# A change to a kernel

A Trainium2 kernel in raw Bass. Each change is traced through the code before it is run; then its result is given, and at the end why.

## The inputs

From the reference program:

~~~python
D_MODEL = 2048
BATCH = 1
SEQ = 256
DEPTH = 1
CHUNK = 64
D_MIX = D_MODEL
NORM_EPS = 1e-6
DSA_WIDTH = D_MIX // 2
DSA_HEAD_DIM = 128
DSA_HEADS = DSA_WIDTH // DSA_HEAD_DIM
IDX_HEADS = 16
IDX_DIM = 64
TOPK_MAX = 256
ROPE_THETA = 10000.0
RWKV_WIDTH = D_MIX - DSA_WIDTH
RWKV_HEAD_DIM = 64
RWKV_HEADS = RWKV_WIDTH // RWKV_HEAD_DIM
DECAY_LORA = 64
AICL_LORA = 64
GATE_LORA = 160
GN_EPS = 64e-5
N_GROUPS = 4
EXPERTS_PER_GROUP = 4
N_EXPERTS = N_GROUPS * EXPERTS_PER_GROUP
TOP_K_IN_GROUP = 2
D_EXPERT = 512
DSA_SPLITS = (DSA_WIDTH, DSA_WIDTH, DSA_WIDTH, IDX_HEADS * IDX_DIM, IDX_DIM, IDX_HEADS)
RWKV_SPLITS = (RWKV_WIDTH, DECAY_LORA, RWKV_WIDTH, RWKV_WIDTH, AICL_LORA, GATE_LORA)
DSA_COLS = sum(DSA_SPLITS)
RWKV_COLS = sum(RWKV_SPLITS)
IN_COLS = DSA_COLS + RWKV_COLS
A_HEADS = 8
A_EXPAND = 128
A_HEAD_V = 128
A_WIDTH = A_HEADS * A_EXPAND
A_CHUNK = 16
B_GROUPS = ((128, 1), (512, 4), (2048, 16))
B_HEADS_PER_GROUP = 4
B_HEAD_DIM = 64
C_WIDTH = 768
def setup_inputs(seed=0):
    out = dict(first_inputs(seed))
    for name, value in second_inputs(seed + 1).items():
        if name != "x":
            out[name + "_2"] = value
    return out
def setup_inputs(seed=0):
    import zlib
    import numpy as np
    out = dict(_drawn_inputs(seed))
    spreads = {}
    factors = {'q_gain': 7.277,
     'k_gain': 8.0,
     'k_k': 22.336,
     'k_a': 3.0,
     'ln_x_w': 6.824,
     'ln_x_b': 26.91,
     'b_route_group': 8.0,
     'b_route_expert': 29.315,
     'rel_bias_2': 49.662,
     'mix_norm_pre_2': 5.194,
     'mix_norm_post_2': 86.251,
     'b_gate_2': 37.926,
     'hgrn_norm_w_2': 53.989,
     'conv_b_2': 64.0,
     'conv_ln_g_2': 200.0,
     'conv_ln_b_2': 200.0,
     'mlp_norm_pre_2': 21.656,
     'mlp_norm_post_2': 88.651,
     'g_ffn': 4.797}
    for name, (base, spread) in spreads.items():
        noise = np.random.default_rng([zlib.crc32(name.encode()), seed]).standard_normal(out[name].shape)
        drawn = base * np.exp(spread * noise) if base else spread * noise
        out[name] = __import__('jax').numpy.asarray(drawn.astype(out[name].dtype))
    for name, factor in factors.items():
        out[name] = (out[name] * factor).astype(out[name].dtype)
    return out
~~~

## The kernel

This version passes the check below. Parts that the changes do not touch are left out, as marked.

~~~python
from contextlib import ExitStack
import numpy as np
import concourse.bass as bass
from concourse import mybir
F32 = mybir.dt.float32
F32R = mybir.dt.float32r
U32 = mybir.dt.uint32
ALU = mybir.AluOpType
ACT = mybir.ActivationFunctionType
AX = mybir.AxisListType
P = 128
D = 2048
S = 256
T = S // P
KT = D // P
RING = 8
FEW = 4
KC = 4
# ... lines 19 to 21 left out
IH, ID = 16, 64
AW = NH * HD
RH, RN = 16, 64
TOPK = 64
QCH = 64
LW, LA, LG = 64, 64, 160
DSA_COLS = 3 * AW + IH * ID + ID + IH
RW_COLS = 3 * AW + LW + LA + LG
IN1 = DSA_COLS + RW_COLS
W1 = IN1 // 24
NG, EPG = 4, 4
NE = NG * EPG
FE = 512
SLICES = 16
GH, GK = 8, 128
GW = GH * GK
BH, BD = 12, 64
# ... lines 39 to 66 left out
        block = u // (2 * h) == w // (2 * h)
# ... lines 68 to 77 left out
    half = width // 2
    inv = np.float32(10000.0) ** (-np.arange(half, dtype=np.float32) * np.float32(2.0 / width))
    ang = (np.arange(S, dtype=np.float32)[:, None] * inv[None, :]).astype(np.float32)
    both = np.stack([np.cos(ang.astype(np.float64)), np.sin(ang.astype(np.float64))])
# ... lines 82 to 97 left out
COL = {}
# ... lines 99 to 103 left out
MAIN = COL["rw_ident"][0]
RW0, HG0, RT0 = COL["rw_ident"][0], COL["hg_diag"][0], COL["rt_ahead"][0]
def over(ap, axis, n):
    a = ap.unsqueeze(axis)
    shape = list(a.shape)
    shape[axis] = n
    return a.broadcast_to(shape)
class Steps:
    def __init__(self, engine, sem):
        self.engine, self.sem, self.n = engine, sem, 0
    def __call__(self, ins):
        self.n += 1
        ins.then_inc(self.sem, 1)
        self.engine.wait_ge(self.sem, self.n)
        return ins
class Ring:
    def __init__(self, nc, sem, buf):
        self.buf = buf
        self.full = [sem(f"slot{i}_full") for i in range(RING)]
        self.free = [sem(f"slot{i}_free") for i in range(RING)]
        self.loads, self.uses = [0] * RING, [0] * RING
    def packed(self, cols, slots):
        flat = self.buf[:].rearrange("p s k n -> p (s k n)")
        return flat[:, 0:slots * KC * cols].rearrange("p (s k n) -> p s k n", s=slots, n=cols)
    def load(self, sp, slot, src, k, cols=NB, view=None):
        sp.wait_ge(self.free[slot], k)
        dst = (self.buf if view is None else view)[:, slot, :, 0:cols]
        sp.dma_start(dst, src).then_inc(self.full[slot], 16)
    def first(self, sp, src, slots=RING, begin=0, view=None):
        for j in range(begin, slots):
            ap = src(0, j)
            self.load(sp, j, ap, self.loads[j] + 1, ap.shape[-1], view)
            self.loads[j] += 1
    def rest(self, sp, src, iters, body, slots=RING, beside=lambda i, j: None):
# ... lines 138 to 149 left out
    def done(self, engine, j, i, body, slots=RING):
        engine.wait_ge(self.free[j % slots], i * (body // slots) + (self.uses[j % slots] + j // slots + 2))
# ... lines 152 to 154 left out
class Split:
    HALF = KC // 2
    def __init__(self, stage, ring, act, body, ready=None, slots=RING, width=NB, view=None, align=512):
        self.view = ring.buf if view is None else view
        self.ring, self.act, self.body, self.nc = ring, act, body, stage.chip.nc
        self.ready, self.slots = ready is not None, slots
        self.w = [stage.sb(f"w_{n}", [P, 4, self.HALF, width], F32R, align) for n in ("hi", "lo")]
        self.a = ready if self.ready else [stage.sb(f"a_{n}", [P, KT, S], F32R, align) for n in ("hi", "lo")]
        self.hi_done, self.lo_done, self.half_used, self.act_hi, self.act_lo = (
            stage.sem(n) for n in ("hi_done", "lo_done", "half_used", "act_hi", "act_lo"))
# ... lines 165 to 167 left out
    def begin_scalar(self, sc, cols=lambda j: NB):
        for q in range(4):
            ks = slice(q * KC, (q + 1) * KC)
            self.nc.scalar.copy(self.a[0][:, ks], self.act[:, ks]).then_inc(self.act_hi, 1)
            if q < 2:
                self.hi(sc, q, 0, cols(q))
    def begin_vector(self, ve, cols=lambda j: NB):
        for q in range(4):
            ks = slice(q * KC, (q + 1) * KC)
            ve.wait_ge(self.act_hi, q + 1)
            self.nc.vector.tensor_tensor(self.a[1][:, ks], self.act[:, ks], self.a[0][:, ks].bitcast(F32),
                                         ALU.subtract).then_inc(self.act_lo, 1)
            if q < 2:
                self.lo(ve, q, 0, cols(q))
    def begin_tensor(self, pe):
        pe.sem_inc(self.half_used, 2)
    def part_hi(self, q):
        ks = slice(q * KC, (q + 1) * KC)
        self.nc.scalar.copy(self.a[0][:, ks], self.act[:, ks]).then_inc(self.act_hi, 1)
    def part_lo(self, ve, q):
        ks = slice(q * KC, (q + 1) * KC)
        ve.wait_ge(self.act_hi, q + 1)
        self.nc.vector.tensor_tensor(self.a[1][:, ks], self.act[:, ks], self.a[0][:, ks].bitcast(F32),
                                     ALU.subtract).then_inc(self.act_lo, 1)
    def chunks(self, make, engine, i, first, last, cols=lambda j: NB):
# ... lines 193 to 198 left out
    def done(self, engine, j, i=0):
# ... lines 200 to 202 left out
    def hi_half(self, sc, j, half, i, cols=NB):
        ring, slot = self.ring, j % self.slots
# ... lines 205 to 210 left out
        self.nc.scalar.copy(self.w[0][:, self._half(j, half), :, 0:cols],
                            self.view[:, slot, ks, 0:cols]).then_inc(self.hi_done, 1)
    def hi(self, sc, j, i, cols=NB):
        for half in range(2):
            self.hi_half(sc, j, half, i, cols)
    def lo_half(self, ve, j, half, i, cols=NB):
        ve.wait_ge(self.hi_done, self._halves(j, half, i))
        ks, q = slice(half * self.HALF, (half + 1) * self.HALF), self._half(j, half)
        self.nc.vector.tensor_tensor(self.w[1][:, q, :, 0:cols], self.view[:, j % self.slots, ks, 0:cols],
                                     self.w[0][:, q, :, 0:cols].bitcast(F32), ALU.subtract).then_inc(self.lo_done, 1)
    def lo(self, ve, j, i, cols=NB):
        for half in range(2):
            self.lo_half(ve, j, half, i, cols)
    def use_half(self, pe, j, half, out, parts, k0, first, last, cols=NB, tiles=T, i=0):
# ... lines 225 to 234 left out
        mm.then_inc(self.half_used if half == 0 else self.ring.free[j % self.slots], 1)
    def use(self, pe, j, i, out, parts, k0, first, last, cols=NB, tiles=T):
        if not self.ready:
            pe.wait_ge(self.act_lo, k0 // KC + 1)
        for half in range(2):
# ... lines 240 to 246 left out
def inverse_root(nc, step, x, y, tmp, asked, rooted):
    step.engine.sem_inc(asked, 1)
    step.engine.wait_ge(rooted, 1)
    step(nc.vector.reciprocal(y, y))
    step(nc.vector.tensor_tensor(tmp, y, y, ALU.mult))
    step(nc.vector.tensor_tensor(tmp, tmp, x, ALU.mult))
    step(nc.vector.tensor_scalar(tmp, tmp, -0.5, 1.5, ALU.mult, ALU.add))
    step(nc.vector.tensor_tensor(y, y, tmp, ALU.mult))
def root(nc, x, y, asked, rooted):
    nc.scalar.wait_ge(asked, 1)
    nc.scalar.activation(y, x, ACT.Sqrt).then_inc(rooted, 1)
class Chip:
    def __init__(self, nc, ctx, dram):
        self.nc, self.dram = nc, dram
        self.psum = ctx.enter_context(nc.psum_tensor("psum", [P, 8, 512], F32))
        self.const = ctx.enter_context(nc.sbuf_tensor("const", [P, MAIN], F32))
        self.ring = Ring(nc, lambda n: ctx.enter_context(nc.semaphore(n)),
                         ctx.enter_context(nc.sbuf_tensor("ring", [P, RING, KC, NB], F32)))
        self.cols = ctx.enter_context(nc.sbuf_tensor("cols", [P, P], F32))
        self.warm = ctx.enter_context(nc.sbuf_tensor("warm", [P, 1], F32))
    def c(self, name):
        at, n = COL[name]
        return self.const[:, at:at + n]
    def warm_root(self):
        self.nc.scalar.activation(self.warm[:], self.c("ones")[:, 0:1], ACT.Sqrt)
class Stage:
    def __init__(self, chip, name):
        self.chip, self.name, self.ctx, self.sems = chip, name, ExitStack(), []
    def __enter__(self):
        return self
    def __exit__(self, *error):
        if error[0] is None:
            for sem in self.sems:
                self.chip.nc.gpsimd.sem_clear(sem)
                self.chip.nc.release_semaphore(sem)
        return self.ctx.__exit__(*error)
    def sb(self, name, shape, dt=F32, align=32):
        return self.ctx.enter_context(self.chip.nc.sbuf_tensor(f"{self.name}_{name}", shape, dt, align_bytes=align))
    def sem(self, name):
        self.sems.append(self.chip.nc.alloc_semaphore(f"{self.name}_{name}"))
# ... lines 287 to 292 stand in the diff
               ("conv_b_2", CT), ("conv_ln_g_2", CT), ("conv_ln_b_2", CT), ("hgrn_lb_logits_2", GH)):
# ... lines 294 to 338 stand in the diff
        self.mean, self.rs, self.tmp = (st.sb(f"n_{n}", [P, T]) for n in ("mean", "rs", "tmp"))
        self.dve, self.asked, self.rooted, self.scaled, self.turned, self.left, self.left2 = (
            st.sem(f"n_{n}") for n in ("dve", "asked", "rooted", "scaled", "turned", "left", "left2"))
        self.groups = KT // 2
    def bank(self, g):
        return self.chip.psum[:, 2 + g % 6]
    def root(self):
        root(self.chip.nc, self.mean[:], self.rs[:], self.asked, self.rooted)
    def factors(self, ve):
        nc, step = self.chip.nc, Steps(ve, self.dve)
        step(nc.vector.tensor_reduce(self.mean[:], self.sums, AX.X, ALU.add))
        step(nc.vector.tensor_scalar(self.mean[:], self.mean[:], 1.0 / D, 1e-6, ALU.mult, ALU.add))
        inverse_root(nc, step, self.mean[:], self.rs[:], self.tmp[:], self.asked, self.rooted)
    def scale(self, q):
        at = slice(q * NB, (q + 1) * NB)
        for t in range(T):
            ins = self.chip.nc.vector.tensor_scalar(self.y[:, t, at], self.x[:, t, at], self.rs[:, t:t + 1], None, ALU.mult)
            ins.then_inc(self.scaled, 1)
    def tensor(self, pe):
        nc = self.chip.nc
        for g in range(self.groups):
            pe.wait_ge(self.scaled, T * (g // 2 + 1))
            if g >= 6:
                pe.wait_ge((self.left, self.left2)[g % 2], (g - 6) // 2 + 1)
            turn(nc, pe, self.bank(g), self.chip.c("ident"),
                 [self.y[:, t, k * P:(k + 1) * P] for k in (2 * g, 2 * g + 1) for t in range(T)], self.turned)
    def leave_scalar(self, sc, q):
        g = 2 * q
        sc.wait_ge(self.turned, g + 1)
        for k in (2 * g, 2 * g + 1):
            ins = self.chip.nc.scalar.activation(self.out[:, k], self.bank(g)[:, k % 2 * S:(k % 2 + 1) * S], ACT.Identity,
                                                 scale=self.gain[:, k:k + 1],
# ... lines 371 to 380 left out
    def parts_hi(self, sc, split):
        self.leave_scalar(sc, 0)
        for q in range(KC):
            if q + 1 < KC:
                self.leave_scalar(sc, q + 1)
            sc.wait_ge(self.left, q + 1)
            sc.wait_ge(self.left2, q + 1)
            split.part_hi(q)
    def parts_lo(self, ve, split, first, second):
        self.leave_vector(ve, 0)
        first()
        for q in range(KC):
            if q + 1 < KC:
                self.leave_vector(ve, q + 1)
            split.part_lo(ve, q)
            if q == 0:
                second()
class Modulation:
    def __init__(self, chip, ctx):
        nc = chip.nc
        self.chip, self.used, self.loaded, self.left, self.start = chip, 0, 0, 0, 0
        self.row = ctx.enter_context(nc.sbuf_tensor("ada_row", [P, NB], F32))
        self.copied, self.stored = (ctx.enter_context(nc.semaphore(f"ada_{n}")) for n in ("copied", "stored"))
        at = CC["c_2"][0]
        self.c = lambda k: chip.cols[:, at + k:at + k + 1].broadcast_to([P, 32])
        self.bank = lambda part: chip.psum[:, 7]
# ... lines 407 to 411 left out
    def spares(self, st, tiles, totals, conditioned):
        self.tiles, self.totals, self.conditioned = tiles, totals, conditioned
        self.filled = [st.sem(f"filled{n}") for n in range(3)]
        self.spent, self.summed = st.sem("spent"), st.sem("summed")
# ... lines 416 to 418 left out
        part, half = divmod(group, 2)
# ... lines 420 to 422 left out
    def spare_sync(self, sp):
        w = self.chip.dram["w_ada_2"][0]
        for u in range(self.units):
# ... lines 426 to 430 left out
            sp.dma_start(self.tiles[u % 3], w[k * P:(k + 1) * P, at:at + D // 2]).then_inc(self.filled[u % 3], 16)
    def spare_vector(self, ve):
        nc, at = self.chip.nc, CC["c_2"][0]
        for u in range(self.units):
# ... lines 435 to 437 left out
            if u == 0:
                ve.wait_ge(self.conditioned, 1)
            if k == 0 and group >= 2:
                ve.wait_ge(self.summed, group - 1)
# ... lines 442 to 448 left out
    def spare_tensor(self, pe):
        nc = self.chip.nc
        for group in range(self.units // KT):
            part, half = divmod(group, 2)
            yield self.spare_tick(group * KT + KT - 1) + 4
            if half == 0 and part:
                pe.wait_ge(self.copied, part)
# ... lines 456 to 460 left out
            mm.then_inc(self.summed, 1)
    def spare_scalar(self, sc):
        for part in range(self.SPARE // KT):
            yield self.spare_tick(part * 2 * KT + 2 * KT - 1) + 6
            sc.wait_ge(self.summed, 2 * part + 2)
# ... lines 466 to 469 left out
        ring = self.chip.ring
# ... lines 471 to 473 left out
        ring, n = self.chip.ring, (upto - self.start) // RING
        ring.loads, ring.uses = [x + n - 1 for x in self.loads], [x + n for x in self.uses]
    def load(self, sp, upto):
        for j in range(self.loaded, upto):
            self.chip.ring.load(sp, j % RING, self.source(0, 0), self.loads[j % RING] + (j - self.start) // RING)
            self.loaded += 1
    def use(self, pe, n):
        ring, nc = self.chip.ring, self.chip.nc
        for j in range(self.used, self.used + n):
            part, k = divmod(j, KT)
            if k == 0 and part:
                pe.wait_ge(self.copied, part)
            pe.wait_ge(ring.full[j % RING], 16 * (self.uses[j % RING] + (j - self.start) // RING + 1))
            self.product(pe, j, ring.buf[:, j % RING]).then_inc(ring.free[j % RING], 1)
# ... lines 488 to 509 left out
def rwkv(chip, mixT, x1, vt, bonus, ada):
    nc, d, bank = chip.nc, chip.dram, chip.psum
# ... lines 512 to 519 left out
    half = lambda i: slice(H * i, H * i + H)
    heads = lambda a: a.rearrange("p t (h c) -> p t h c", h=RH)
    with Stage(chip, "rw") as st:
# ... lines 523 to 528 left out
        norm, stat, newton = (st.sb(n, [P, T, RH]) for n in ("norm", "stat", "newton"))
# ... lines 530 to 537 left out
        rows = pool_[:, 7168:7168 + 3 * AW].rearrange("p (j n) -> p j n", j=3)
# ... lines 539 to 541 left out
        tmp = rk = y
# ... lines 543 to 550 left out
        X, Av, v, v_prev, Ga, mu_v = part(0), part(0), part(2), part(3), part(3), flat(state[:])
# ... lines 552 to 554 left out
        slot = lambda a, t, hp, q: a[:, ((t * 2 + hp) * Q + q) * H:((t * 2 + hp) * Q + q + 1) * H]
# ... lines 556 to 567 left out
        at = lambda r0, a, n: d["proj1"][r0:r0 + S, DSA_COLS + a:DSA_COLS + a + n].rearrange("(t p) n -> p t n", p=P)
# ... lines 569 to 768 left out
                        mm = nc.tensor.transpose(bank[0:n, j, t * P:(t + 1) * P], cur[:, t, at_:at_ + n], chip.c("ident"))
# ... lines 770 to 966 left out
    nc, d, ring, bank = chip.nc, chip.dram, chip.ring, chip.psum
# ... lines 968 to 972 left out
    pair = lambda b: slice((b % 2) * T, (b % 2) * T + T)
# ... lines 974 to 977 left out
        split = Split(st, ring, mixT, body, slots=FEW)
        lnr = st.sb("lnr", [P, 2, AW])
        norm, stat, newton = (st.sb(n, [P, T, RH]) for n in ("norm", "stat", "newton"))
        x_in, left, rows_in, dve, centred, squared, asked, rooted, ready, turned, moved = (
            st.sem(n) for n in ("x_in", "left", "rows_in", "dve", "centred", "squared", "asked", "rooted", "ready",
                                "turned", "moved"))
# ... lines 984 to 1098 left out
CAP, AT = (0, P, 86, 64), (0, 0, P, P + 86)
# ... lines 1100 to 1104 left out
    def __init__(self, chip, st):
        self.d = chip.dram
        self.w, self.b = st.sb("w", [P, KT, NG + NE]), st.sb("b", [P, NG + NE])
        self.masks = st.sb("masks", [P, NCONST - RT0])
        self.w_in, self.b_in, self.masks_in = (st.sem(n) for n in ("w_in", "b_in", "masks_in"))
    def load(self, sp):
        w, b, d = self.w, self.b, self.d
        sp.dma_start(w[:, :, 0:NG], d["w_route_group"][0].rearrange("(k p) n -> p k n", p=P)).then_inc(self.w_in, 16)
        sp.dma_start(w[:, :, NG:], d["w_route_expert"][0].rearrange("(k p) n -> p k n", p=P)).then_inc(self.w_in, 16)
        sp.dma_start(b[:, 0:NG], row(d["b_route_group"])).then_inc(self.b_in, 16)
        sp.dma_start(b[:, NG:], row(d["b_route_expert"])).then_inc(self.b_in, 16)
        sp.dma_start(self.masks[:], d["consts"][:, RT0:NCONST]).then_inc(self.masks_in, 16)
def normed_parts(chip, name, x, y, parts, gain, ada, inputs):
    nc, bank = chip.nc, chip.psum
    with Stage(chip, name) as st:
        mean, scale, tmp = st.sb("mean", [P, T]), st.sb("scale", [P, T]), st.sb("tmp", [P, T])
        summed, dve, asked, rooted, scaled, turned, hi_made, lo_made = (
            st.sem(n) for n in ("summed", "dve", "asked", "rooted", "scaled", "turned", "hi_made", "lo_made"))
        groups = KT // 2
        src = lambda k: bank[:, k // 2 % 4, k % 2 * S:(k % 2 + 1) * S]
        with nc.Block() as block:
            @block.sync
            def _(sp):
                inputs.load(sp)
                ada.load(sp, 80)
# ... lines 1130 to 1165 left out
class Routing:
    def __init__(self, ctx, nc):
        sb = lambda n, s, dt=F32, align=32: ctx.enter_context(nc.sbuf_tensor(f"rt_{n}", s, dt, align_bytes=align))
        self.order = sb("order", [P, NG], mybir.dt.int32)
        self.share, self.slot_share = sb("share", [P, T, EPG]), sb("slot_share", [P, NG, EPG])
        self.parts = [sb(f"a_{n}", [P, KT, S], F32R, ALIGN) for n in ("hi", "lo")]
        self.slot_parts = sb("s", [P, KT, T * PITCH], F32R)
# ... lines 1173 to 1176 left out
        at = group[ROUNDS[s][0]] * EPG + ROUNDS[s][1]
# ... lines 1178 to 1180 left out
    nc, d, bank = chip.nc, chip.dram, chip.psum
# ... lines 1182 to 1191 left out
        tmp = st.sb("tmp", [P, T, NG, EPG])
        size, rank, of = st.sb("size", [P, NG]), st.sb("rank", [P, NG]), st.sb("of", [P, NG, NG])
        place, mine, where = st.sb("place", [P, T]), st.sb("mine", [P, T]), st.sb("where", [P, T, NG])
        ahead, orders = st.sb("ahead", [P, T, NG]), st.sb("orders", [P, NG])
# ... lines 1196 to 1211 left out
            def _(sp):
                sp.wait_ge(ordered, 1)
                chip.ring.first(sp, expert_chunk(sp, rt, source))
# ... lines 1215 to 1384 left out
    both = "U0 t U1 d0 U2 d1 U3 d2 d3 U4 u0 U5 u1 U6 u2 U7 u3 u4 T u5 D0 u6 D1 u7 D2 D3"
# ... lines 1386 to 1395 left out
    nc, ring, bank, d = chip.nc, chip.ring, chip.psum, chip.dram
# ... lines 1397 to 1399 left out
    tiles = lambda s: T if rank(s) == 0 else 1
    rows = lambda s: P if rank(s) == 0 else CAP[rank(s)]
    both = lambda s: rank(s) == BOTH
    wide = lambda s: T * rows(s) if both(s) else rows(s)
    half = CAP[BOTH]
# ... lines 1405 to 1411 left out
        split = Split(st, ring, None, body, ready=rt.parts, align=ALIGN)
# ... lines 1413 to 1417 left out
        act_done, he_done, turned, heT_hi, heT_lo, added, placed, returned = (
            st.sem(n) for n in ("act_done", "he_done", "turned", "heT_hi", "heT_lo", "added", "placed", "returned"))
# ... lines 1420 to 1436 left out
            def _(sp):
                chunk = expert_chunk(sp, rt, source)
                sp.wait_ge(ada.stored, 16 * 5)
                sp.dma_start(mod_rows, d["mod"][0:1, 0:5 * D].rearrange("a (r p) -> (a r) p", p=P)).then_inc(mod_in, 16)
                sp.dma_start(mod_bias, d["b_ada_2"][:, 0:5 * D].rearrange("a (r p) -> (a r) p", p=P)).then_inc(mod_in, 16)
                ring.rest(sp, chunk, 1, body)
                ring.first(sp, next_weights, FEW)
# ... lines 1444 to 1644 left out
    nc, ring, bank, d = chip.nc, chip.ring, chip.psum, chip.dram
# ... lines 1646 to 1652 left out
    pair = lambda b: 4 if b % 2 == 0 else 6
    base = lambda e: n_up + e * one
    at = lambda i, e, step, first: i * (per * step) + (e * step + first)
    with Stage(chip, "mlp") as st:
        split = Split(st, ring, act, body, slots=FEW)
        spare = ring.buf[:, FEW:].rearrange("p s k n -> p s (k n)")
        tiles, total = (spare[:, 0], spare[:, 1]), spare[:, 2]
# ... lines 1660 to 1662 left out
        norm = Normed(chip, st, x, out, n_sums[:], act, gain, shift)
        r_ss, r_rs, r_nt = (st.sb(n, [P, T]) for n in ("r_ss", "r_rs", "r_nt"))
        r_dve, r_asked, r_rooted, r_summed, n_summed, cleared = (
            st.sem(n) for n in ("r_dve", "r_asked", "r_rooted", "r_summed", "n_summed", "cleared"))
# ... lines 1667 to 1669 left out
        act_done, he_done, turned, heT_hi, heT_lo, added = (
            st.sem(n) for n in ("act_done", "he_done", "turned", "heT_hi", "heT_lo", "added"))
        weight, squares, warm = st.sb("weight", [P, D]), st.sb("squares", [P, T, D // NB]), st.sb("warm", [P, 1])
        ss, rs, nt = (st.sb(n, [P, T]) for n in ("ss", "rs", "nt"))
        rows_in, dve, squared, asked, rooted, summed, stored = (
            st.sem(n) for n in ("rows_in", "dve", "squared", "asked", "rooted", "summed", "stored"))
# ... lines 1676 to 1723 left out
                def step(i, e):
                    up(i, base(e))
                    down(i, e, base(e) + n_up)
                    pe.wait_ge(added, at(i, e, 4, 4))
                    turn_he(i, e)
# ... lines 1729 to 1765 left out
                def step(i, e):
                    turned_hi(i, e)
                    hi(i, base(e), 2, 6)
                    f(i, e, base(e) + 3)
                    hi(i, base(e), 6, one + 2)
# ... lines 1771 to 1815 left out
                def step(i, e):
                    turned_lo(i, e)
                    lo(i, base(e), 2, n_up + 2)
                    f(i, e)
                    for b in range(4):
                        lo(i, base(e), n_up + 2 + b, n_up + 3 + b)
                        add(i, e, b, base(e) + n_up + b)
# ... lines 1823 to 1872 left out
def turn(nc, pe, bank, ident, src, turned):
    for q, x in enumerate(src):
        mm = nc.tensor.transpose(bank[:, q * P:(q + 1) * P], x, ident)
    mm.then_inc(turned, 1)
# ... lines 1877 to 1879 left out
    def __init__(self, *parts):
        self.now, self.parts = 0, [[part, next(part)] for part in parts]
# ... lines 1882 to 1887 left out
        while any(due is not None for _, due in self.parts):
            self()
class Rooms:
    def __init__(self, chip, st):
        self.slots = chip.ring.buf[:, FEW:].rearrange("p s k n -> p (s k n)")
        self.work = None
        self.tab, self.most, self.total = st.sb("tab", [BUCKETS + 1, BH]), st.sb("most", [P, 2, 1]), st.sb("total", [P, 2, 1])
# ... lines 1895 to 1902 left out
        self.chip = chip
# ... lines 1904 to 1928 left out
        nc, step = self.chip.nc, Steps(ve, self.dve)
# ... lines 1930 to 1943 left out
        self.chip, self.start, self.stored = chip, start, stored
# ... lines 1945 to 1949 left out
        self.mean, self.var, self.rs, self.nt = (rooms.slot(2, n * S, S) for n in range(4))
# ... lines 1951 to 1965 left out
        for x, at in ((self.a, self.C0), (self.g, self.C0 + CW)):
            sp.dma_start(x, d["proj2"][:, at:at + CW].rearrange("(t p) n -> p t n", p=P)).then_inc(self.ag_in, 16)
    def tensor(self, pe, bias):
        chip, nc, bank = self.chip, self.chip.nc, self.chip.psum
# ... lines 1970 to 1989 left out
        nc, bank = self.chip.nc, self.chip.psum
# ... lines 1991 to 2005 left out
        nc, bank, acc, step = self.chip.nc, self.chip.psum, self.acc, Steps(ve, self.dve)
# ... lines 2007 to 2423 left out
class Merge:
    def __init__(self, chip, st, rooms, yT, part, post):
# ... lines 2426 to 2443 left out
def second_mixers(chip, x1, yT, gain, shift, sums, squares, weights, next_weights):
# ... lines 2445 to 2448 left out
    rows = d["proj2"].rearrange("(t p) (b n) -> b p t n", p=P, n=W2)
    pair = lambda n: slice(n % 2 * T, n % 2 * T + T)
    of_span = lambda b: slice(2 * b, 2 * b + T)
    with Stage(chip, "mx") as st:
        split = Split(st, ring, yT, body, slots=FEW)
        norm = Normed(chip, st, x1, chip.ring.buf[:, FEW:FEW + T].rearrange("p t k n -> p t (k n)"), sums[:], yT, gain, shift)
        braw, bias2, ones2 = st.sb("braw", [33, NB]), st.sb("bias2", [33, NB], F32R), st.sb("ones2", [33, P], F32R)
        rooms, early = Rooms(chip, st), ExitStack()
        out = early.enter_context(nc.sbuf_tensor("mx_out", [P, 2, T, NB], F32))
        n_work = 3 * KC * NB + RT0 - HG0 + GK + 4 * GH + 3 * T * GH
        rooms.work = early.enter_context(nc.sbuf_tensor("mx_work", [P, n_work], F32))
        evicted, b_in, b_hi, b_lo, b_used = (st.sem(n) for n in ("evicted", "b_in", "b_hi", "b_lo", "b_used"))
# ... lines 2461 to 2470 left out
        items = len(da.items)
        with nc.Block() as block:
# ... lines 2473 to 2510 left out
            def _(pe):
# ... lines 2512 to 2526 left out
                def product(j, i, q, half):
                    k = RANGES[q] * KC + half * split.HALF
                    b = next(b for b, (lo, hi) in enumerate(SPANS) if lo <= k < hi)
                    first, last = k == (0, GH, 12)[b], k == (GH - 2, GH, 10)[b]
# ... lines 2531 to 2575 left out
            def _(sc):
# ... lines 2577 to 2591 left out
                def square(b):
                    for t in range(T):
                        sc.wait_ge(mg.left, T * b + t + 1)
                        if b or t:
                            sc.wait_ge(mg.squared, T * b + t)
                        nc.scalar.activation(mg.junk[:], bank[:, of_span(b % 3).start + t], ACT.Square,
                                             accum_out=squares[:, t, b:b + 1]).then_inc(mg.squared, 1)
# ... lines 2599 to 2707 left out
class SparseAttention:
    A, B, C, E = 46, 68, 104, 156
    def __init__(self, chip, st, pool, lent, qkT, mixT, in_dram):
        self.chip, self.mixT, self.in_dram = chip, mixT, in_dram
        rows = lambda a, n: a.rearrange("p (t n) -> p t n", n=n)
# ... lines 2713 to 2773 left out
    def turn(self, pe, g):
        src, _ = self.turn_of(g)
        if g >= 3:
            pe.wait_ge(self.left, g - 2 if g <= IH // 4 else g - 1)
        turn(self.chip.nc, pe, self.chip.psum[:, 4 + g % 3], self.chip.c("ident"),
             [x[:, t, at:at + P] for x, t, at in src], self.turned)
    def tensor(self, pe):
# ... lines 2781 to 2792 left out
        for t in range(T):
            for h2 in range(IH // 2):
# ... lines 2795 to 2799 left out
                for j in range(2):
                    lo = j * ID
# ... lines 2802 to 2850 left out
    def scalar(self, sc):
# ... lines 2852 to 2873 left out
        for a in range(2):
            for t in range(T):
                for h in range(NH):
# ... lines 2877 to 2884 left out
                    nc.scalar.activation(self.junk[:, t, at], self.qk[:, a, t, at], ACT.Square,
                                         accum_out=self.ss[:, a, t, h:h + 1]).then_inc(self.squared, 1)
# ... lines 2887 to 2895 left out
        for m in range(len(self.pairs) + 2):
# ... lines 2897 to 2903 left out
            if m < len(self.pairs):
# ... lines 2905 to 2908 left out
                for j in range(2):
                    nc.scalar.activation(self.prob[:, m % 4, j, 0:keys(t)], self.logit[:, m % 4, j, 0:keys(t)], ACT.Exp,
                                         bias=self.most[:, m % 4, j:j + 1],
                                         accum_out=self.total[:, m % 4, j:j + 1]).then_inc(self.expd, 1)
            if 1 <= m <= len(self.pairs):
# ... lines 2914 to 2919 left out
                nc.scalar.copy(dst, src).then_inc(self.pt_left, 1)
# ... lines 2921 to 2936 left out
    def vector(self, ve):
# ... lines 2938 to 2940 left out
        tmp, w = self.tmp, self.w
# ... lines 2942 to 2955 left out
        ve.sem_inc(self.ready, 1)
# ... lines 2957 to 2969 left out
        def admit(t):
            for c in range(2):
                lo, adm = c * QCH, (2 * t + c + 1) * QCH
# ... lines 2973 to 2999 left out
        ve.wait_ge(self.rows_in, 64)
        for a in range(2):
# ... lines 3002 to 3013 left out
            ve.sem_inc(self.ready, 1)
        for m in range(len(self.pairs) + 1):
# ... lines 3016 to 3023 left out
            if m < len(self.pairs):
# ... lines 3025 to 3031 left out
                                                    ALU.mult, ALU.add))
                nc.vector.tensor_reduce(self.most[:, m % 4], x, AX.X, ALU.max, negate=True).then_inc(self.masked, 1)
BLOCKS1 = [9, 10, 11, 12, 13] + list(range(9)) + list(range(14, 24))
def first_stream(chip, pool, sums, qkT, actT, gain, weights, dst, first_row, ada):
    nc, ring, d, bank = chip.nc, chip.ring, chip.dram, chip.psum
    blocks = len(BLOCKS1)
    body = blocks * KC
    rows = dst[first_row:first_row + S].rearrange("(t p) (b n) -> b p t n", p=P, n=W1)
    pair = lambda n: slice(n % 2 * T, n % 2 * T + T)
    tiles = lambda a: a.rearrange("p (t n) -> p t n", t=T)
# ... lines 3042 to 3048 stand in the diff
        def in_dram(engine, n):
            for q in range(2):
                engine.wait_ge(stored[q], 16 * ((n + 1 - q) // 2))
        da = SparseAttention(chip, st, pool, flat[:, FEW * KC * NB:], qkT, actT, in_dram)
        free, totals = flat[:, FEW * KC * W1:FEW * KC * NB], st.sb("totals", [P, 2, D // 2])
        ada.spares(st, [free[:, n * (D // 2):(n + 1) * (D // 2)] for n in range(3)], [totals[:, n] for n in range(2)],
                   conditioned)
        with nc.Block() as block:
# ... lines 3057 to 3064 stand in the diff
                    if m < body:
                        ring.load(sp, m % FEW, weights(0, m), ring.loads[m % FEW] + m // FEW, W1, split.view)
                    tick()
                tick.rest()
                for n in range(FEW):
                    ring.loads[n] += body // FEW - 1
                    split.done(sp, body - FEW + n)
                sp.wait_ge(ada.spent, ada.units)
# ... lines 3073 to 3083 stand in the diff
                        if c == half == 0 and n >= 2:
                            pe.wait_ge(evicted, n - 1)
                        if n == 0 and half == 0:
                            pe.wait_ge(split.act_lo, c + 1)
                        split.use_half(pe, j, half, lambda t: bank[:, pair(n).start + t, 0:W1], split.parts, c * KC,
                                       c == half == 0, c == KC - 1 and half == 1, W1)
                        tick()
                tick.rest()
            @block.scalar
            def _(sc):
                tick = Ticks(da.scalar(sc), ada.spare_scalar(sc))
# ... lines 3095 to 3106 stand in the diff
                        if j + 2 < body:
# ... lines 3108 to 3132 stand in the diff
        ada.spared()
def load_order(d):
    win, wout = weight_blocks(d["w_in"][0], W1), weight_blocks(d["w_out"][0], NB)
    gate = d["w_e_gate"][0].rearrange("e (c k p) n -> e c p k n", p=P, k=KC)
    up = d["w_e_up"][0].rearrange("e (c k p) n -> e c p k n", p=P, k=KC)
    down = d["w_e_down"][0].rearrange("e (k p) (b n) -> e b p k n", p=P, n=NB)
    def staggered(i, j, n_up, per):
        one = n_up + KC
        m, q = i * per + (j - n_up) // one, (j - n_up) % one
        if isinstance(i, int) and m < 0:
            return True, 0, j
# ... lines 3144 to 3162 left out
    return {
        "win": lambda i, j: win[BLOCKS1[j // KC], j % KC],
        "wout": lambda i, j: chunk_of(wout, j // KC, j % KC),
        "moe": expert,
        "stream": stream,
        "mlp": mlp,
    }
def program(nc, d):
    src = load_order(d)
    with ExitStack() as ctx:
        chip = Chip(nc, ctx, d)
        gain = lambda n: chip.cols[:, CC[n][0]:CC[n][0] + KT]
        actT = ctx.enter_context(nc.sbuf_tensor("actT", [P, KT, S], F32))
# ... lines 3176 to 3183 stand in the diff
            vt, bonus = st.sb("vt", [P, T * AW]), st.sb("bonus", [P, T, RH])
            rwkv(chip, actT, x1, vt, bonus, ada)
            mix_output(chip, actT, x1, vt, bonus, ada, src["wout"], ada.source)
        ada.begin()
        modc = ctx.enter_context(nc.sbuf_tensor("modc", [P, 6 * KT], F32))
        squares = ctx.enter_context(nc.sbuf_tensor("squares", [P, T, D // NB], F32))
        with ExitStack() as moe:
            rt = Routing(moe, nc)
            y = actT[:].rearrange("p (t k) s -> p t (k s)", t=T)
            with Stage(chip, "rin") as rin:
                inputs = RouteInputs(chip, rin)
                normed_parts(chip, "norm_ffn", x1, y, rt.parts, gain("g_ffn"), ada, inputs)
                he, sums = y[:, 0, 0:T * FE].rearrange("p (t n) -> p t n", t=T), y[:, 1]
                back = y[:, 0, T * FE:T * FE + (NG - 1) * S].rearrange("p (r s) -> p r s", s=S)
                ada.end(80)
                route(chip, y, rt, back, gain("g_ffn"), ada, inputs, src["moe"])
            experts(chip, x1, rt, back, he, sums, ada, y[:, 0, D - 2 * P:], modc, squares, src["moe"], src["stream"])
        with ExitStack() as second:
            part = lambda j: modc[:, j * KT:(j + 1) * KT]
            squares2 = second.enter_context(nc.sbuf_tensor("squares2", [P, T, D // NB], F32))
            second_mixers(chip, x1, actT, part(1), part(0), squares, squares2, src["stream"], src["mlp"])
            h2T = second.enter_context(nc.sbuf_tensor("h2T", [P, KT, S], F32))
            y2 = actT[:].rearrange("p (t k) s -> p t (k s)", t=T)
            feed_forward(chip, h2T, y2, src["mlp"], 2, x1, squares2, part(4), part(3), 5, "mlp_norm_post_2")
_INS = ["x", "g_mix", "w_in", "rwkv_shift_mix", "q_gain", "k_gain", "w0", "w_decay_up", "a0", "w_aicl_up",
# ... lines 3209 to 3214 left out
def declare(nc, arrays):
# ... lines 3216 to 3219 left out
    d["proj2"] = nc.dram_tensor("proj2", (S, IN2), F32, kind="Internal").ap()
    d["bias_rows"] = nc.dram_tensor("bias_rows", (BH, P, BVEC), F32, kind="Internal").ap()
# ... lines 3222 to 3239 left out
~~~

## The check

Each version is built for the chip and then run in the instruction-level simulator with its race detector on. The run must end, and the outputs must be finite and agree with the reference within bounds. A version can fail by a data race, a semaphore race, a deadlock, NaN or inf, wrong values, a read of memory that it has not written, or a refusal by the build. The simulator fills memory that was never written with NaN and refuses most reads of bytes that still belong to an earlier tile. The race detector takes semaphore waits and drains, with what follows from them, as order. Queue order serves between TensorE's matmuls and transposes, except in the row-tile case below; on another engine it does not order a compute instruction's write after an earlier compute instruction's read, whatever the distance. It also counts as data races, when nothing orders them, two engines on one PSUM bank and 32-partition quadrant, reads included; two matmuls from different row tiles of one tiling mode into one bank and quadrant; and two Pool instructions in which different Q7 cores both read or both write the same 16 partitions, the cores being counted from each operand's start partition. A wait on an engine's compute instruction covers its earlier compute instructions. Most reads of SBUF or PSUM bytes last written under another tensor's name are refused, padding included.

## Change 1, to the kernel above

~~~diff
--- before.py
+++ after.py
@@ -287,6 +287,90 @@
         return self.sems[-1]
     def steps(self, engine, name):
         return Steps(engine, self.sem(name))
+class RawRows:
+    BANKS = 5
+    def __init__(self, chip, st, x, squares, sums, zero, split, gain):
+        self.chip, self.x, self.squares, self.sums, self.zero, self.split, self.gain = chip, x, squares, sums, zero, split, gain
+        self.rows = st.sb("raw_rows", [P, P])
+        self.mean, self.rs, self.tmp = (st.sb(f"raw_{n}", [P, T]) for n in ("mean", "rs", "tmp"))
+        (self.loaded, self.gain_in, self.rows_in, self.turned, self.copied, self.cleared, self.x_turned, self.summed,
+         self.dve, self.asked, self.rooted, self.factored) = (st.sem(f"raw_{n}") for n in (
+             "loaded", "gain_in", "rows_in", "turned", "copied", "cleared", "x_turned", "summed", "dve", "asked",
+             "rooted", "factored"))
+        self.x_in = [st.sem(f"raw_x_in{t}") for t in range(T)]
+        self.par = chip.psum[:, 7, 0:NPAR]
+        self.early = CC["g_mix"][1]
+    def src(self, k):
+        return self.chip.psum[:, 2 + k // 2 % self.BANKS, k % 2 * S:(k % 2 + 1) * S]
+    def sync(self, sp):
+        src = self.chip.dram["x"][0].rearrange("(t p) n -> t p n", p=P)
+        for t in range(T):
+            sp.dma_start(self.x[:, t], src[t]).then_inc(self.x_in[t], 16)
+    def pool(self, po):
+        self.chip.nc.gpsimd.memset(self.zero, 0.0).then_inc(self.cleared, 1)
+    def load(self, sc):
+        d = self.chip.dram
+        sc.dma_start(self.chip.const[:], d["consts"][:, 0:MAIN]).then_inc(self.loaded, 16)
+        for name, (at, n) in CC.items():
+            src = d[name]
+            if name == "conv_b_2" or len(src.shape) == 2:
+                src = src.rearrange("a (r p) -> (a r) p", p=P)
+            sc.dma_start(self.rows[at:at + n, :], src).then_inc(self.gain_in if name == "g_mix" else self.rows_in, 16)
+        sc.wait_ge(self.loaded, 16)
+        self.chip.warm_root()
+    def tensor(self, pe):
+        nc, ident = self.chip.nc, self.chip.c("ident")
+        pe.wait_ge(self.loaded, 16)
+        pe.wait_ge(self.gain_in, 16)
+        nc.tensor.transpose(self.par[:, 0:self.early], self.rows[0:self.early, :],
+                            ident[0:self.early, 0:self.early]).then_inc(self.turned, 1)
+        for t in range(T):
+            pe.wait_ge(self.x_in[t], 16)
+        for g in range(KT // 2):
+            if g >= self.BANKS:
+                pe.wait_ge(self.split.act_lo, (g - self.BANKS) // 2 + 1)
+            turn(nc, pe, self.chip.psum[:, 2 + g % self.BANKS], ident,
+                 [self.x[:, t, k * P:(k + 1) * P] for k in (2 * g, 2 * g + 1) for t in range(T)], self.x_turned)
+            if g == self.BANKS - 1:
+                pe.wait_ge(self.rows_in, 16 * (len(CC) - 1))
+                pe.wait_ge(self.copied, 1)
+                nc.tensor.transpose(self.par, self.rows[0:NPAR, :], ident[0:NPAR, 0:NPAR]).then_inc(self.turned, 1)
+    def part_hi(self, sc, q):
+        if q == 0:
+            sc.wait_ge(self.copied, 1)
+        for k in range(q * KC, (q + 1) * KC):
+            if k % 2 == 0:
+                sc.wait_ge(self.x_turned, k // 2 + 1)
+            ins = self.chip.nc.scalar.activation(self.split.a[0][:, k], self.src(k), ACT.Identity,
+                                                 scale=self.gain[:, k:k + 1])
+            if k % 2 == 1:
+                ins.then_inc(self.split.act_hi, 1)
+    def part_lo(self, ve, q):
+        for k in range(q * KC, (q + 1) * KC):
+            if k % 2 == 0:
+                ve.wait_ge(self.split.act_hi, k // 2 + 1)
+            ins = self.chip.nc.vector.scalar_tensor_tensor(self.split.a[1][:, k], self.src(k), self.gain[:, k:k + 1],
+                                                           self.split.a[0][:, k].bitcast(F32), ALU.mult, ALU.subtract)
+        ins.then_inc(self.split.act_lo, 1)
+    def gains(self, ve):
+        ve.wait_ge(self.turned, 1)
+        self.chip.nc.vector.tensor_copy(self.chip.cols[:, 0:self.early], self.par[:, 0:self.early]).then_inc(self.copied, 1)
+    def columns(self, ve):
+        ve.wait_ge(self.turned, 2)
+        self.chip.nc.vector.tensor_copy(self.chip.cols[:, self.early:NPAR], self.par[:, self.early:]).then_inc(self.copied, 1)
+    def square(self, sc):
+        for t in range(T):
+            self.chip.nc.scalar.activation(self.squares[:, t], self.x[:, t], ACT.Square,
+                                           accum_out=self.sums[:, t]).then_inc(self.summed, 1)
+    def root(self):
+        root(self.chip.nc, self.mean[:], self.rs[:], self.asked, self.rooted)
+    def factors(self, ve):
+        nc, step = self.chip.nc, Steps(ve, self.dve)
+        ve.wait_ge(self.summed, T)
+        step(nc.vector.tensor_reduce(self.mean[:], self.sums, AX.X, ALU.add))
+        step(nc.vector.tensor_scalar(self.mean[:], self.mean[:], 1.0 / D, 1e-6, ALU.mult, ALU.add))
+        inverse_root(nc, step, self.mean[:], self.rs[:], self.tmp[:], self.asked, self.rooted)
+        ve.sem_inc(self.factored, 1)
 CC = {}
 _n = 0
 for _k, _r in (("g_mix", KT), ("g_ffn", KT), ("mix_norm_pre_2", KT), ("mlp_norm_pre_2", KT), ("c_2", KT),
@@ -294,45 +378,6 @@
     CC[_k] = (_n, _r)
     _n += _r
 NPAR = _n
-def load_parameters(chip, x, y, sums, zero, first_weights):
-    nc, ring, d = chip.nc, chip.ring, chip.dram
-    with Stage(chip, "par") as st:
-        rows = st.sb("rows", [P, P])
-        loaded, rows_in, turned, cleared = (st.sem(n) for n in ("loaded", "rows_in", "turned", "cleared"))
-        x_in = [st.sem(f"x_in{t}") for t in range(T)]
-        with nc.Block() as block:
-            @block.sync
-            def _(sp):
-                src = d["x"][0].rearrange("(t p) n -> t p n", p=P)
-                for t in range(T):
-                    sp.dma_start(x[:, t], src[t]).then_inc(x_in[t], 16)
-                ring.first(sp, first_weights, 3, 0, ring.packed(W1, FEW))
-            @block.tensor
-            def _(pe):
-                for slot in range(RING):
-                    pe.sem_inc(ring.free[slot], 1)
-                pe.wait_ge(loaded, 16)
-                pe.wait_ge(rows_in, 16 * len(CC))
-                nc.tensor.transpose(chip.psum[:, 0, 0:NPAR], rows[0:NPAR, :],
-                                    chip.c("ident")[0:NPAR, 0:NPAR]).then_inc(turned, 1)
-            @block.vector
-            def _(ve):
-                nc.vector.memset(zero, 0.0).then_inc(cleared, 1)
-                ve.wait_ge(turned, 1)
-                nc.vector.tensor_copy(chip.cols[:, 0:NPAR], chip.psum[:, 0, 0:NPAR]).then_inc(cleared, 1)
-            @block.scalar
-            def _(sc):
-                sc.dma_start(chip.const[:], d["consts"][:, 0:MAIN]).then_inc(loaded, 16)
-                for name, (at, n) in CC.items():
-                    src = d[name]
-                    if name == "conv_b_2" or len(src.shape) == 2:
-                        src = src.rearrange("a (r p) -> (a r) p", p=P)
-                    sc.dma_start(rows[at:at + n, :], src).then_inc(rows_in, 16)
-                sc.wait_ge(loaded, 16)
-                chip.warm_root()
-                for t in range(T):
-                    sc.wait_ge(x_in[t], 16)
-                    nc.scalar.activation(y[:, t], x[:, t], ACT.Square, accum_out=sums[:, t])
 class Normed:
     def __init__(self, chip, st, x, y, sums, out, gain, shift=None):
         self.chip, self.x, self.y, self.sums, self.out, self.gain, self.shift = chip, x, y, sums, out, gain, shift
@@ -3042,7 +3087,7 @@
     flat = ring.buf[:].rearrange("p s k n -> p (s k n)")
     with Stage(chip, "in1") as st:
         split = Split(st, ring, actT, body, slots=FEW, width=W1, view=ring.packed(W1, FEW))
-        norm = Normed(chip, st, tiles(pool[:, 0:T * D]), tiles(pool[:, T * D:]), sums, actT, gain)
+        raw = RawRows(chip, st, tiles(pool[:, 0:T * D]), tiles(pool[:, T * D:]), sums, qkT[0:1, 0:RW_COLS], split, gain)
         out = st.sb("out", [P, 2, T, W1])
         evicted, zeroed, conditioned = (st.sem(n) for n in ("evicted", "zeroed", "conditioned"))
         stored = [st.sem(f"stored{n}") for n in range(2)]
@@ -3057,8 +3102,10 @@
             @block.sync
             def _(sp):
                 tick = Ticks(da.sync(sp), ada.spare_sync(sp))
+                raw.sync(sp)
+                ring.first(sp, weights, FEW, 0, split.view)
+                sp.wait_ge(raw.cleared, 1)
                 sp.dma_start(d["proj1"][0:1, DSA_COLS:IN1], qkT[0:1, 0:RW_COLS]).then_inc(zeroed, 16)
-                ring.first(sp, weights, FEW, 3, split.view)
                 for j in range(body):
                     tick()
                     m = j + FEW
@@ -3073,11 +3120,16 @@
                 sp.wait_ge(da.ov_left, len(da.pairs))
                 sp.wait_ge(zeroed, 16)
                 in_dram(sp, blocks)
+            @block.gpsimd
+            def _(po):
+                raw.pool(po)
             @block.tensor
             def _(pe):
                 tick = Ticks(da.tensor(pe), ada.spare_tensor(pe))
+                for slot in range(RING):
+                    pe.sem_inc(ring.free[slot], 1)
                 split.begin_tensor(pe)
-                norm.tensor(pe)
+                raw.tensor(pe)
                 for j in range(body):
                     n, c = divmod(j, KC)
                     for half in range(2):
@@ -3095,12 +3147,12 @@
                 def store(n):
                     sc.wait_ge(evicted, n + 1)
                     sc.dma_start(rows[BLOCKS1[n]], out[:, n % 2]).then_inc(stored[n % 2], 16)
-                norm.root()
+                raw.load(sc)
                 for j in range(2):
+                    raw.part_hi(sc, j)
                     split.hi(sc, j, 0, W1)
-                norm.parts_hi(sc, split)
-                at, n = CC["c_2"]
-                nc.scalar.activation(chip.cols[:, at:at + n], chip.cols[:, at:at + n], ACT.Silu).then_inc(conditioned, 1)
+                raw.part_hi(sc, 2)
+                at, n_ = CC["c_2"]
                 for j in range(body):
                     n, c = divmod(j, KC)
                     for half in range(2):
@@ -3108,25 +3160,45 @@
                             split.hi_half(sc, j + 2, half, 0, W1)
                         if c == half == 0 and n > 0:
                             store(n - 1)
+                        if j == 0 and half == 1:
+                            raw.part_hi(sc, 3)
+                        if j == 1 and half == 1:
+                            raw.square(sc)
+                        if j == KC - 1 and half == 0:
+                            raw.root()
+                            sc.wait_ge(raw.copied, 2)
+                            nc.scalar.activation(chip.cols[:, at:at + n_], chip.cols[:, at:at + n_],
+                                                 ACT.Silu).then_inc(conditioned, 1)
                         if c == KC - 1 and half == 1:
                             split.done(sc, j)
+                            if n == 0:
+                                sc.wait_ge(raw.factored, 1)
                             if n >= 2:
                                 sc.wait_ge(stored[n % 2], 16 * (n // 2))
-                            nc.scalar.copy(out[:, n % 2], bank[:, pair(n), 0:W1]).then_inc(evicted, 1)
+                            for t in range(T):
+                                ins = nc.scalar.activation(out[:, n % 2, t], bank[:, pair(n).start + t, 0:W1],
+                                                           ACT.Identity, scale=raw.rs[:, t:t + 1])
+                            ins.then_inc(evicted, 1)
                         tick()
                 tick.rest()
                 store(blocks - 1)
             @block.vector
             def _(ve):
                 tick = Ticks(da.vector(ve), ada.spare_vector(ve))
-                norm.factors(ve)
-                for q in range(KC):
-                    norm.scale(q)
-                norm.parts_lo(ve, split, lambda: split.lo(ve, 0, 0, W1), lambda: split.lo(ve, 1, 0, W1))
+                raw.gains(ve)
+                for j in range(2):
+                    raw.part_lo(ve, j)
+                    split.lo(ve, j, 0, W1)
+                raw.part_lo(ve, 2)
                 for j in range(body):
                     for half in range(2):
                         if j + 2 < body:
                             split.lo_half(ve, j + 2, half, 0, W1)
+                        if j == 0 and half == 1:
+                            raw.part_lo(ve, 3)
+                            raw.columns(ve)
+                        if j == KC - 1 and half == 0:
+                            raw.factors(ve)
                         tick()
                 tick.rest()
         ring.used(1, body, FEW)
@@ -3176,8 +3248,6 @@
         ada = Modulation(chip, ctx)
         with Stage(chip, "pro") as st:
             pool, qkT, sums0 = st.sb("pool", [P, 2 * T * D]), st.sb("qkT", [P, 2 * NH * S]), st.sb("sums", [P, T, 1])
-            tiles = lambda n: pool[:, n * T * D:(n + 1) * T * D].rearrange("p (t n) -> p t n", t=T)
-            load_parameters(chip, tiles(0), tiles(1), sums0, qkT[0:1, 0:RW_COLS], src["win"])
             first_stream(chip, pool, sums0[:], qkT, actT, gain("g_mix"), src["win"], d["proj1"], 1, ada)
         x1 = ctx.enter_context(nc.sbuf_tensor("x1", [P, T, D], F32))
         with Stage(chip, "rws") as st:
~~~

### Trace

1. Hunks in diff order.
- New class `RawRows`: 14 semaphores, `raw_rows` [128,128], three [P,2] tiles, PSUM banks 2..6 through `src` and bank 7 through `par`.
- `load_parameters` goes, with its block, its end barrier and its slot credits.
- `first_stream` builds `raw` in place of `norm`.
- Sync: x load, four ring slots, zero-row DMA after `cleared`.
- Pool: memset of `qkT[0:1, 0:RW_COLS]`.
- Tensor: slot credits, then `raw.tensor`.
- Scalar: load, split parts, squares, root, Silu, scaled eviction.
- Vector: gains, low parts, columns, factors.
- `program` drops the call and `tiles`.

2. Arithmetic. Formerly rows were scaled by the inverse root and the gain before projection. Now `activation(split.a[0][:, k], src(k), Identity, scale=gain)` rounds x·gain to F32R, and `scalar_tensor_tensor(..., ALU.mult, ALU.subtract)` makes x·gain − hi. The root factor moves to `scale=raw.rs[:, t:t + 1]` at eviction. The output has tokens on partitions, and `rs[:, t]` is per token of tile t, so the row scale commutes with the projection. Values agree.

3. Operand legality. The vector instruction takes in0 from PSUM, in1 from SBUF and a [P,1] pointer scalar; the Trainium skill's PSUM page permits one tensor input from PSUM, so this is legal. Every compute operand in `RawRows` starts at partition 0. The Pool memset touches SBUF only. Transposes read SBUF and write fp32 PSUM.

4. Parameters. Is `rows[0:16]` complete before the first transpose? PE waits `loaded` 16 and `gain_in` 16, which only the g_mix DMA raises. The second transpose waits `rows_in` at 16·(len(CC)−1), the full sum of the others, and `copied` 1. So vector's read of bank 7 in `gains` ends before PE writes bank 7 again, and the 16-row and NPAR-row transposes are ordered by semaphore, not merely by queue. `columns` waits `turned` 2 and copies only columns from 16 up, so it does not touch the gains that scalar may be reading.

5. Gain visibility. Scalar waits `copied` 1 before k=0. Vector wrote the gains itself, and the skill's VectorE page warns that the DRAIN makes no same-engine read-after-write safe. Its first use follows `ve.wait_ge(self.split.act_hi, 1)`; that increment is by scalar after `copied` 1, so completion is established.

6. Transposed banks. g=0..4 fill banks 2..6. g=5 returns to bank 2 with `act_lo` ≥ 1 (k 0..3 read by vector, after scalar); g=6 to bank 3, also ≥ 1; g=7 to bank 4, ≥ 2, covering k=4,5. `act_hi` is raised on odd k, once per bank, and vector waits k//2+1: k=0 waits 1, k=8 waits 5, k=14 waits 8. Scalar and vector therefore never share a bank at once. Matmul block n=0 uses banks 0 and 1; n=1 uses 2 and 3, after PE waited `act_lo` up to 4 at n=0, c=3. No collision.

7. Start-up cycle. Scalar: part 0, hi 0, part 1, hi 1, part 2. Vector: gains, part 0, lo 0, part 1, lo 1, part 2. PE reaches g=5 after `act_lo` 1, which needs only x_turned 2. Part 2 on scalar needs x_turned 6, so g=5. g=7 needs `act_lo` 2, which needs x_turned 4 and lo 0, whose hi 0 is earlier on scalar. PE then uses chunk 0, freeing the half that hi_half(2, 0) needs. At j=0, half 1, scalar makes part 3 (x_turned 7, 8) and vector follows. Chunk 2 needs `act_lo` 3, given before the vector loop; chunk 3 needs 4, given at j=0. No cycle.

8. Root hand-off. At j=3, half 0 scalar first issues hi_half(5, 0), then waits `asked`. Vector at the same place does lo_half(5, 0), waits `summed` 2 (squares were queued at j=1), and raises `asked`; scalar answers `rooted`. Vector ends with `factored`; scalar awaits it at j=3, half 1 before block 0's eviction. `copied` 2 comes from vector at j=0. This closes, provided no vector tick waits for later scalar work.

9. That proviso concerns `if u == 0: ve.wait_ge(self.conditioned, 1)`. Silu formerly ran before the loop; now it follows the root at j=3. Could vector's spare work block on `conditioned` within the first six ticks, before `raw.factors`? Then scalar would wait `asked` and vector `conditioned`. The first due tick lies in `spare_tick`, left out, so the printed lines neither show nor exclude it. It remains the largest risk.

10. Ring credits. PE increments all eight `free` semaphores before its waits in `raw.tensor`; `ring.first` waits 1 on slots 0..3 and each `loads` becomes 1. The m=4 load waits 1+1=2, as formerly. Scalar's chunk wait lines are left out but see the same counts.

11. x and pool. PE waits both `x_in`; scalar's square follows its x_turned waits, so x is present. It writes the second half of `pool`, formerly the normalised rows, now dead. Attention loads into `pool` go through `in_dram`, hence `stored`, hence `evicted`, which scalar raises after its squares and after the matmuls that follow PE's transposes. Any earlier writer to `pool` in `da` is in omitted lines.

12. Zero row. SP waits `cleared` before the DMA reads 3360 columns of `qkT`; the 4096-column tile holds them. Destination row 0 of `proj1` is disjoint from stores starting at row 1. The end wait on `zeroed` stays.

13. Eviction and columns. Two activations per block, the second increments `evicted` and covers the first; `out` reuse still waits `stored`. Silu in place waits `copied` 2, so vector's columns have landed. `factored` need be awaited once only, since `rs` does not change.

14. Space and names. `in1` gains 512 bytes for `raw_rows`; the three small tiles replace those of `Normed`. The total cannot be formed. `CC` and `NPAR` are bound before any method runs. No printed later line uses the removed `tiles`.

15. Weighing. No printed line yields a certain fault. The riskiest new access is vector's PSUM read in `part_lo` alongside scalar and PE, closed by `ve.wait_ge(self.split.act_hi, k // 2 + 1)` and the `act_lo` wait at g ≥ 5. The remaining danger is a hang if spare work starts before tick six. The forecast is a pass.

Verdict before the run: it passes the check (chance of passing: 75 in 100).

### Result

The version passed the check. It also gave the right result on a Trainium2 chip.

## Why change 1 passed

A near version failed with a data race:

~~~text
PsumBankConflict: PSUM bank conflict (core 0): DVE READ(psum) and the earlier Activation READ(psum) both use PSUM bank 2, partitions 0-31, and nothing orders them: the earlier instruction is Activation instruction #13 and engine DVE is only synchronized with Activation instructions through #12.
Prior Instruction I-3225 : ACT Activation out=[dt.float32r@in1_a_hi_set+256:[[4096, 128], [1, 256]]] in=[dt.float32@psum_set+1280:[[4096, 128], [1, 256]], 0, dt.float32@cols_set+1:[[128, 128], [1, 1]], 0] func=ActivationFunctionType.Identity  update:S[in1_act_hi]++1
[cut]
~~~

From that version to this one:

~~~diff
--- before.py
+++ after.py
@@ -342,9 +342,12 @@
             if k % 2 == 0:
                 sc.wait_ge(self.x_turned, k // 2 + 1)
-            self.chip.nc.scalar.activation(self.split.a[0][:, k], self.src(k), ACT.Identity,
-                                           scale=self.gain[:, k:k + 1]).then_inc(self.split.act_hi, 1)
+            ins = self.chip.nc.scalar.activation(self.split.a[0][:, k], self.src(k), ACT.Identity,
+                                                 scale=self.gain[:, k:k + 1])
+            if k % 2 == 1:
+                ins.then_inc(self.split.act_hi, 1)
     def part_lo(self, ve, q):
         for k in range(q * KC, (q + 1) * KC):
-            ve.wait_ge(self.split.act_hi, k + 1)
+            if k % 2 == 0:
+                ve.wait_ge(self.split.act_hi, k // 2 + 1)
             ins = self.chip.nc.vector.scalar_tensor_tensor(self.split.a[1][:, k], self.src(k), self.gain[:, k:k + 1],
                                                            self.split.a[0][:, k].bitcast(F32), ALU.mult, ALU.subtract)
~~~

The easiest place to break is PSUM banks 2 to 6. `src(k)` puts columns k and k+1 (k even) in the two halves of one bank, and both ScalarE and VectorE read them.

The rule comes from the check and the Trainium skill's PSUM page: two engines on one bank and 32-partition quadrant collide, reads and disjoint columns included. Ordering by k is therefore too fine; it must go by bank.

The near version raised `act_hi` after every k, and vector waited `k + 1`. With k=0 done, vector could read bank 2 while scalar still read its other half. The message shows this pair: the prior activation reads `psum_set+1280`, which is 2·512+256, bank 2's second half, writes `a_hi` at +256 and raises `in1_act_hi`. That is k=1. DVE is synchronized only through #12, so the DVE read is likely that of k=0.

Now scalar increments only under `if k % 2 == 1:`, and vector waits `k // 2 + 1` at even k: k=0 waits for k=1, k=14 for count 8. A bank passes to vector once scalar has left it. TensorE refills it only after `act_lo`, at `(g - self.BANKS) // 2 + 1`.

The trace in hindsight. The forecast was right. Step 6 decided it: `act_hi` rises once per bank, on odd k, and vector waits `k//2+1`, exactly what the near version lacked. Step 15 named the same read and line.

Recounted: six ticks precede `raw.factors`; g=5, 6 and 7 wait `act_lo` 1, 1 and 2; the m=4 load waits 2.

Step 9 rested on left-out lines (`spare_tick`). The pass settles its doubt for the simulator, and the right chip result agrees: vector's spare work does not wait on `conditioned` before the root hand-off. Steps 10 and 11 also left unseen lines open, the chunk waits and any earlier writer to `pool`; the passing run reports no fault there.

To carry over. When two engines read a PSUM tile that another fills, and a change hands it over in pieces, check that each semaphore increment covers every access to the whole bank and quadrant, not just the columns that the next engine reads.
